# A change to a kernel

A Trainium2 kernel in Tile for eight cores. Each change is traced through the code before it is run; then its result is given, and at the end why.

## The inputs

From the reference program:

~~~python
D_MODEL = 1024
BATCH = 1
SEQ = 1024
DEPTH = 1
N_MIXERS = 2
MLSTM_HEADS = 4
MLSTM_DQK = D_MODEL // (2 * MLSTM_HEADS)
MLSTM_DV = D_MODEL // MLSTM_HEADS
MLSTM_QK = MLSTM_HEADS * MLSTM_DQK
MLSTM_V = MLSTM_HEADS * MLSTM_DV
MLSTM_IN = 2 * MLSTM_QK + 2 * MLSTM_V + 2 * MLSTM_HEADS
CHUNK = 64
SCONV_WIDTH = D_MODEL
CONV_K = 3
D_FF = 2816
EPS = 1e-6
kernel_name = "xlstm_shortconv_convffn_hybrid"
_drawn_inputs = setup_float32
def setup_float32(seed: int = 0) -> dict:
    key = jax.random.key(0)
    ks = jax.random.split(key, 24)
    f32 = jnp.float32
    def nrm(k, shape, scale):
        return jax.random.normal(k, shape, f32) * scale
    def gain(k, shape):
        return 1.0 + 0.02 * jax.random.normal(k, shape, f32)
    b_i = 0.1 * jax.random.normal(ks[3], (MLSTM_HEADS,), f32)
    b_f = 3.0 + 0.5 * jax.random.normal(ks[4], (MLSTM_HEADS,), f32)
    return {
        "x": jax.random.normal(ks[0], (BATCH, SEQ, D_MODEL), f32),
        "l0_norm_mix": gain(ks[1], (D_MODEL,)),
        "l0_mlstm_w_in": nrm(ks[2], (D_MODEL, MLSTM_IN), D_MODEL ** -0.5),
        "l0_mlstm_b_gates": jnp.concatenate([b_i, b_f]),
        "l0_mlstm_head_norm": gain(ks[5], (MLSTM_HEADS, MLSTM_DV)),
        "l0_mlstm_w_out": nrm(ks[6], (MLSTM_V, D_MODEL), MLSTM_V ** -0.5),
        "l0_norm_ffn": gain(ks[7], (D_MODEL,)),
        "l0_ffn_w_up": nrm(ks[8], (D_MODEL, 2 * D_FF), D_MODEL ** -0.5),
        "l0_ffn_conv_w": nrm(ks[9], (CONV_K, 2 * D_FF), CONV_K ** -0.5),
        "l0_ffn_conv_b": nrm(ks[10], (2 * D_FF,), 0.02),
        "l0_ffn_w_down": nrm(ks[11], (D_FF, D_MODEL), D_FF ** -0.5),
        "l1_norm_mix": gain(ks[12], (D_MODEL,)),
        "l1_sconv_w_in": nrm(ks[13], (D_MODEL, 3 * SCONV_WIDTH), D_MODEL ** -0.5),
        "l1_sconv_conv_w": nrm(ks[14], (CONV_K, SCONV_WIDTH), CONV_K ** -0.5),
        "l1_sconv_conv_b": nrm(ks[15], (SCONV_WIDTH,), 0.02),
        "l1_sconv_w_out": nrm(ks[16], (SCONV_WIDTH, D_MODEL), SCONV_WIDTH ** -0.5),
        "l1_norm_ffn": gain(ks[17], (D_MODEL,)),
        "l1_ffn_w_up": nrm(ks[18], (D_MODEL, 2 * D_FF), D_MODEL ** -0.5),
        "l1_ffn_conv_w": nrm(ks[19], (CONV_K, 2 * D_FF), CONV_K ** -0.5),
        "l1_ffn_conv_b": nrm(ks[20], (2 * D_FF,), 0.02),
        "l1_ffn_w_down": nrm(ks[21], (D_FF, D_MODEL), D_FF ** -0.5),
        "final_norm": gain(ks[22], (D_MODEL,)),
    }
def setup_float32(seed=0):
    import zlib
    import numpy as np
    out = dict(_drawn_inputs(seed))
    spreads = {}
    factors = {'l0_mlstm_head_norm': 5.104,
     'l0_norm_ffn': 4.199,
     'l0_ffn_conv_b': 4.31,
     'final_norm': 2.818}
    for name, (base, spread) in spreads.items():
        noise = np.random.default_rng([zlib.crc32(name.encode()), seed]).standard_normal(out[name].shape)
        drawn = base * np.exp(spread * noise) if base else spread * noise
        out[name] = __import__('jax').numpy.asarray(drawn.astype(out[name].dtype))
    for name, factor in factors.items():
        out[name] = (out[name] * factor).astype(out[name].dtype)
    return out
def setup_inputs():
    return {k: jnp.asarray(v).astype(jnp.bfloat16) for k, v in setup_float32(0).items()}
~~~

## The kernel

This version passes the check below. Parts that the changes do not touch are left out, as marked.

~~~python
from concourse import mybir, bass
from concourse.libnrt import PhysicalAddress, get_dma_mask_from_physical, logical_to_physical_core_id
from concourse.masks import make_identity
BF = mybir.dt.bfloat16
F32 = mybir.dt.float32
ALU = mybir.AluOpType
ACT = mybir.ActivationFunctionType
EPS = 1e-6
FF = 2816
Q = FF // 4
def input_shard_spec():
    quarter = ("core_b", "hbm")
    return {"x": (None, "core_a", None), "l0_mlstm_head_norm": (quarter, None)}
def _arms(tc):
    for arm in tc.SwitchCoreId([mybir.EngineType.Pool], n=512):
        lg = arm.logical
        base = lg - lg % 8
        phys = [logical_to_physical_core_id(base + r, arm.node_id_4, trn_type="TRN2") for r in range(8)]
        yield lg % 8, phys
def _send(tc, cc, sem, plan):
    for r, phys in _arms(tc):
        todo = plan(r)
        taken = 0
        transfers = []
        for dst_rank, n_eng, pieces in todo:
            legal = get_dma_mask_from_physical(phys[r], phys[dst_rank]) & ~taken
            engines = [e for e in range(16) if legal >> e & 1][:n_eng]
            assert len(engines) == n_eng
            mask = sum(1 << e for e in engines)
            taken |= mask
            pa = PhysicalAddress.from_phys(phys[dst_rank])
            transfers.append(bass.RemoteDMATransfer(
                dma_engine_mask=mask,
                pieces=[([src], [bass.Dst(dst, rid=pa.rid, pnc=pa.pnc, write_sem=sem.sem)]) for src, dst in pieces],
            ))
        if transfers:
            cc.remote_dma_fused(transfers)
def kernel(tc, ins, outs):
    nc = tc.nc
    out = outs[0]
    x = ins["x"]
    w_in = ins["l0_mlstm_w_in"]
    w_up = ins["l0_ffn_w_up"]
    w_down = ins["l0_ffn_w_down"]
    V, S, G, T, Y = nc.vector, nc.scalar, nc.gpsimd, nc.tensor, nc.sync
    with (
        tc.sbuf_pool(name="const", bufs=1) as cp,
        tc.sbuf_pool(name="work", bufs=2) as wk,
        tc.psum_pool(name="ps", bufs=8) as pp,
    ):
        def ps(name="ps"):
            return pp.tile([128, 512], F32, name=name, tag="ps")
        xr = cp.tile([128, 4, 1024], BF, name="xr", tag="A1")
# ... lines 54 to 68 stand in the diff
        stR = cp.tile([128, 260], BF, name="stR")
        hsR = [cp.tile([128, 4, 2, 64], BF, name=f"hsR{j}") for j in range(2)]
        x2R = [cp.tile([128, 4, 8, 64], BF, name=f"x2R{j}") for j in range(2)]
        haR = cp.tile([128, 16], BF, name="haR")
        acR = [cp.tile([128, 22, 64], BF, name=f"acR{j}") for j in range(2)]
        gaR = [cp.tile([128, 4, 1024], BF, name=f"gaR{j}") for j in range(2)]
        shared = [stR[:], haR[:]] + [t[:] for t in hsR + x2R + acR + gaR]
        idb = cp.tile([128, 128], BF, name="idb")
        make_identity(nc, idb[:])
        idf = cp.tile([128, 128], F32, name="idf")
        make_identity(nc, idf[:])
        onesf = cp.tile([128, 128], F32, name="onesf")
        V.memset(onesf[:], 1.0)
        onesn = cp.tile([128, 128], BF, name="onesn")
        V.memset(onesn[:], 1.0 / 1024.0)
        zrow = cp.tile([128, 512], BF, name="zrow")
        V.memset(zrow[:], 0.0)
        triu = cp.tile([128, 128], F32, name="triu")
        G.affine_select(out=triu[:], in_=onesf[:], pattern=[[1, 128]], compare_op=ALU.is_ge, fill=0.0, base=0, channel_multiplier=-1)
        nflag = cp.tile([128, 8], F32, name="nflag")
# ... lines 89 to 121 stand in the diff
            V.tensor_copy(wup[0:1, lo:lo + 4, 0:769:768], gate.rearrange("p (k c) -> p k c", k=4))
            for k in range(lo, lo + 4):
                Y.dma_start(out=wup[:, k, 0:Q], in_=uv[:, k, bass.ds(hq * Q, Q)])
                Y.dma_start(out=wup[:, k, Q + 64:2 * Q], in_=uv[:, k, bass.ds(hq * Q + FF, 640)])
            if lo == 0:
                Y.dma_start(out=wup[:, :, Q:Q + 64], in_=uv[:, :, bass.ds(hq * Q + (FF + 640), 64)])
        cw = cp.tile([44, 128], BF, name="cw")
        cwd = ins["l0_ffn_conv_w"].rearrange("t (g c) -> t g c", g=2)
        cbd = ins["l0_ffn_conv_b"].rearrange("(g c) -> g c", g=2)
        for g in range(2):
            for t in range(4):
                src = cwd[t, g] if t < 3 else cbd[g]
                Y.dma_start(out=cw[t * 10 + g * 5:t * 10 + g * 5 + 5, :], in_=src[bass.ds(hq * Q, 640)].rearrange("(i c) -> i c", c=128))
            Y.dma_start(out=cw[40:43, g * 64:g * 64 + 64], in_=cwd[:, g, bass.ds(hq * Q + 640, 64)])
            Y.dma_start(out=cw[43:44, g * 64:g * 64 + 64], in_=cbd[g:g + 1, bass.ds(hq * Q + 640, 64)])
        wdn = cp.tile([128, 22, 1024], BF, name="wdn")
        def load_down(hs, gate):
            V.tensor_copy(wdn[0:1, hs[0] * 5:hs[-1] * 5 + 5, 0:1], gate[:, 0:5 * len(hs)].unsqueeze(2))
            for h in hs:
                for i in range(5):
                    Y.dma_start(out=wdn[:, h * 5 + i, :], in_=w_down[h * Q + i * 128:h * Q + i * 128 + 128, :])
                p0 = (h % 2) * 64
                Y.dma_start(out=wdn[p0:p0 + 64, 20 + h // 2, :], in_=w_down[h * Q + 640:h * Q + 704, :])
        with tc.collective(replica_groups=[list(range(8))], shared_outs=shared, sems=16) as cc, tc.manual_schedule():
            sems = list(cc.sems)
            def warm(n):
                wp = ps("wp")
# ... lines 149 to 158 stand in the diff
            st = cp.tile([128, 260], BF, name="st")
            V.memset(st[:, 257:258], 0.0)
            lf = cp.tile([128, 5], F32, name="lf")
            V.memset(lf[:, 4:5], 0.0)
            lfp = cp.tile([128, 5], F32, name="lfp")
            V.memset(lfp[:, 0:1], 0.0)
            ssq = cp.tile([128, 4], F32, name="ssq")
            xg = cp.tile([128, 8, 512], BF, name="xg", tag="A2")
            gz = pp.tile([128, 4, 8], F32, name="gz", tag="ps")
            def blk(a):
                return slice(a * 128, a * 128 + 128)
# ... lines 170 to 175 stand in the diff
                pt = pp.tile([128, 8, 128], BF, name="pt", tag="ps")
                pt3 = pt
                if a == 3:
                    pt3 = pp.tile([128, 8, 128], BF, name="pt", tag="ps")
                for k in range(8):
                    T.transpose((pt if k < 5 else pt3)[:, k, :], xr[:, a, k * 128:(k + 1) * 128], idb[:])
                nv = 8 if a < 3 else 5
                if a == 3:
                    r = cp.tile([128, 4], F32, name="r")
                    rsqrt(r[:], ssq[:], 128)
                V.tensor_tensor(out=xg[:, 0:nv, blk(a)], in0=pt[:, 0:nv], in1=gcol[:, 0:nv].unsqueeze(2).to_broadcast([128, nv, 128]), op=ALU.mult)
                for k in range(nv, 8):
# ... lines 188 to 219 stand in the diff
            nb = cp.tile([128, 5], F32, name="nb")
# ... lines 221 to 235 stand in the diff
            kv_evict(1)
            V.tensor_tensor(out=st[:, 258:260].bitcast(F32), in0=mx[:, 0:1], in1=nb[:, 4:5], op=ALU.subtract)
            ws = cp.tile([128, 4], F32, name="ws")
            S.activation(ws[:], gs[:], ACT.Exp, bias=mx[:, 1:2])
            kw = cp.tile([128, 4, 128], BF, name="kw")
            def weigh(c):
                V.tensor_scalar(out=kw[:, c, :], in0=kr[:, c, :], scalar1=ws[:, c:c + 1], scalar2=None, op0=ALU.mult)
            kv(3, full)
            weigh(0)
            weigh(1)
            kv_evict(2)
            weigh(2)
# ... lines 248 to 253 stand in the diff
                    lo = max(t0, c * 128)
                    n = t0 + 256 - lo
                    dm = cp.tile([128, n], BF, name=f"dm{j}{c}")
                    S.activation(dm[:], mbc[:, lo:lo + n], ACT.Exp, bias=gs[:, c:c + 1], scale=-1.0)
                    if c >= 2 * j:
                        G.affine_select(out=dm[:, 0:128], in_=dm[:, 0:128], pattern=[[1, 128]], compare_op=ALU.is_ge, fill=0.0, base=0, channel_multiplier=-1)
                    dms[j, c] = (dm, lo, n)
            stp = ps("stp")
            kT = cp.tile([128, 512], BF, name="kT")
            pkt = pp.tile([128, 512], BF, name="pkt", tag="ps")
            mcp = ps("mcp")
            mcol = cp.tile([128, 4], F32, name="mcol")
            for c in range(4):
                if c == 3:
                    for a in range(4):
                        T.transpose(pkt[:, blk(a)], kr[:, a, :], idb[:])
                    for a in range(2):
                        T.matmul(mcp[:, a:a + 1], lhsT=mbc[0:1, blk(a)], rhs=onesf[0:1, 0:1], start=True, stop=True)
                T.matmul(stp[:, 0:256], lhsT=kw[:, c, :], rhs=vau[:, c, :], start=(c == 0), stop=(c == 3))
            for c in range(4):
                T.matmul(stp[:, 256:257], lhsT=kw[:, c, :], rhs=onec[:], start=(c == 0), stop=(c == 3))
            for a in range(2, 4):
                T.matmul(mcp[:, a:a + 1], lhsT=mbc[0:1, blk(a)], rhs=onesf[0:1, 0:1], start=True, stop=True)
            S.copy(st[:, 0:257], stp[:, 0:257])
            _send(tc, cc, sems[0], lambda q: [((q + 4) % 8, 8, [(st[:], stR[:])])])
            decay(0)
            load_up(0, st[0:1, 0:8])
            V.tensor_copy(mcol[:], mcp[:, 0:4])
            V.tensor_scalar(out=rq[:, 0:4], in0=r[:], scalar1=float(128 ** -0.5), scalar2=None, op0=ALU.mult)
            V.tensor_scalar(out=rq[:, 4:8], in0=r[:], scalar1=0.5, scalar2=None, op0=ALU.mult)
            qT = cp.tile([128, 512], BF, name="qT")
            def queries(v):
                pq = ps("pq")
# ... lines 287 to 296 stand in the diff
            nqs = {}
            scs = []
# ... lines 299 to 330 stand in the diff
                for c in range(a + 1):
                    p, lo = pT[j, c]
# ... lines 333 to 359 stand in the diff
                V.scalar_tensor_tensor(out=sc[:, 2:4], in0=sc[:, 0:2], scalar=-1.0, in1=em, op0=ALU.mult, op1=ALU.max)
                V.tensor_tensor(out=sc[:, 2:4], in0=sc[:, 0:2], in1=sc[:, 2:4], op=ALU.max)
                V.reciprocal(out=sc[:, 4:6], in_=sc[:, 2:4])
            def mix_den2(j):
                sc = scs[j]
                V.tensor_tensor(out=sc[:, 6:8], in0=sc[:, 4:6], in1=sc[:, 4:6], op=ALU.mult)
                V.tensor_tensor(out=sc[:, 8:10], in0=sc[:, 10:12], in1=sc[:, 6:8], op=ALU.mult)
                V.tensor_scalar(out=sc[:, 8:10], in0=sc[:, 8:10], scalar1=EPS, scalar2=None, op0=ALU.add)
            def mix_pow(j):
                sc = scs[j]
# ... lines 370 to 379 stand in the diff
            def heads(j):
                for u in range(2):
                    tp = pp.tile([128, 2, 128], BF, name="tp", tag="ps")
                    for v in range(2):
                        T.transpose(tp[:, v, :], hgs[j, u][:, v * 128:(v + 1) * 128], idb[:])
                    src = tp[:].rearrange("p v (q t) -> p q v t", q=2)
                    if u == 0:
                        S.copy(hsT[j][:, 0:2], src)
                    else:
                        V.tensor_copy(hsT[j][:, 2:4], src)
                _send(tc, cc, sems[1 + j], lambda q, j=j: [
                    ((q // 4) * 4 + (q + i) % 4, 4, [(hsT[j][:, (q + i) % 4], hsR[j][:, q % 4])]) for i in range(4)])
            x2t = cp.tile([128, 2, 8, 64], F32, name="x2t", tag="A3")
            x2 = [x2t[:, j] for j in range(2)]
            x2nt = cp.tile([128, 2, 8, 64], BF, name="x2nt", tag="A4")
            x2n = [x2nt[:, j] for j in range(2)]
            sqs, xgs, rps, r2s = {}, {}, {}, {}
            xbs = {}
            def out_proj(j, half):
                if half == 0:
                    cc.wait_inc(sems[1 + j], 16, acquire=[hsR[j][:]])
                    sqs[j] = wk.tile([128, 8, 64], BF, name="sq", tag="sq")
                    xgs[j] = wk.tile([128, 8, 64], F32, name="xgf", tag="xgf", bufs=1)
                xb = pp.tile([128, 4, 64], F32, name="xb", tag="ps")
                xbs[j, half] = xb
                d0 = half * 4
                for d in range(4):
                    for k in range(8):
                        T.matmul(xb[:, d, :], lhsT=wout[:, k, (d0 + d) * 128:(d0 + d + 1) * 128], rhs=hsR[j][:, k // 2, k % 2, :], start=(k == 0), stop=(k == 7))
            def out_ev(j, half):
                d0 = half * 4
                dd = slice(d0, d0 + 4)
                xb = xbs[j, half]
                V.tensor_tensor(out=x2[j][:, dd], in0=xb[:], in1=xT[:, j, dd], op=ALU.add)
                S.activation(sqs[j][:, dd], x2[j][:, dd], ACT.Square)
                G.tensor_tensor(out=xgs[j][:, dd], in0=x2[j][:, dd], in1=gcol[:, 8 + d0:12 + d0].unsqueeze(2).to_broadcast([128, 4, 64]), op=ALU.mult)
            r2s = {}
            def ffn_norm1(j):
                rps[j] = ps("rp")
                for d in range(8):
                    T.matmul(rps[j][0:64, 0:1], lhsT=sqs[j][:, d, :], rhs=onesn[:, 0:1], start=(d == 0), stop=(d == 7))
                r2s[j] = wk.tile([64, 1], F32, name="r2", tag="r2")
                rsqrt(r2s[j][:], rps[j][0:64, 0:1], 64)
            def ffn_norm2(j):
                T.matmul(rps[j][:, 64:128], lhsT=r2s[j][:].to_broadcast([64, 128]), rhs=idf[0:64, 0:64], start=True, stop=True)
                V.tensor_tensor(out=x2n[j], in0=xgs[j][:], in1=rps[j][:, 64:128].unsqueeze(1).to_broadcast([128, 8, 64]), op=ALU.mult)
                if j == 1:
                    V.tensor_copy(hal[:], x2n[1][:, :, 62:64])
                    hal2 = hal[:].rearrange("p k t -> p (k t)")
                    _send(tc, cc, sems[5], lambda q: [
                        (4 - (q // 4) * 4 + i, 2, [(hal2, haR[:])]) for i in range(4)] if q % 4 == 3 else [])
                _send(tc, cc, sems[3 + j], lambda q, j=j: [
                    ((q // 4) * 4 + (q + i) % 4, 4, [(x2n[j], x2R[j][:, q % 4])]) for i in range(4)])
            xT = cp.tile([128, 2, 8, 64], BF, name="xT")
            def own_rows(j):
# ... lines 435 to 485 stand in the diff
            mix_den(1)
            out_proj(0, 1)
            out_ev(0, 1)
# ... lines 489 to 501 stand in the diff
            V.tensor_copy(cwf[:, :, 0:10], cpp[:, 0:40].rearrange("p (t i) -> p t i", t=4))
            V.tensor_copy(cwf[:, :, 10:11], cpp[:, 40:44].unsqueeze(2))
            def wtile(k, i):
                c = i * 128 if i < 5 else 640 if i == 10 else 768 + (i - 5) * 128
                return wup[:, k, c:c + 128]
            pS = cp.tile([128, 11, 2 + 512], BF, name="pS", tag="A1")
            act2 = cp.tile([128, 2, 4, 6, 64], BF, name="act2", tag="A2")
            act = [act2[:, j] for j in range(2)]
            order = [0, 5, 1, 6, 2, 7, 3, 8, 4, 9, 10]
            us = {}
            def up(j, i):
                pu = ps("pu")
                for k in range(8):
                    T.matmul(pu[:, 0:256], lhsT=wtile(k, i), rhs=x2R[j][:, :, k, :], start=(k == 0), stop=(k == 7))
                S.copy(pS[:, i, 2 + j * 256:258 + j * 256], pu[:, 0:256])
                u = wk.tile([128, 256], BF, name="u", tag="u", bufs=12)
                S.activation(u[:], pu[:, 0:256], ACT.Identity, scale=cwf[:, 2, i:i + 1], bias=cwf[:, 3, i:i + 1])
                us[j, i] = u
            def glu_silu(j, i, gg, vv, lo):
                sg = wk.tile([128, 256], BF, name="sg", tag="sg", bufs=3)
                S.activation(sg[lo:128, :], gg, ACT.Silu)
                E = V if j == 1 and i == 4 else G
                E.tensor_tensor(out=act[j][lo:128, :, i, :], in0=sg[lo:128, :].rearrange("p (q t) -> p q t", q=4), in1=vv.rearrange("p (q t) -> p q t", q=4), op=ALU.mult)
            def conv(j, i):
                u = us[j, i]
                lo = 2 - 2 * j
                o = j * 256 + lo
                n = 256 - lo
                for t in (1, 0):
                    V.scalar_tensor_tensor(out=u[:, lo:256], in0=pS[:, i, o + t:o + t + n], scalar=cwf[:, t, i:i + 1], in1=u[:, lo:256], op0=ALU.mult, op1=ALU.add)
                return u
            def conv_head():
                hd = cp.tile([128, 11, 2], F32, name="hd")
                hu = cp.tile([128, 11, 2], F32, name="hu")
                def tap(t):
                    return cwf[:, t, :].unsqueeze(2).to_broadcast([128, 11, 2])
                V.tensor_tensor(out=hd[:], in0=pS[:, :, 2:4], in1=tap(2), op=ALU.mult)
                V.tensor_tensor(out=hd[:], in0=hd[:], in1=tap(3), op=ALU.add)
                for t in range(2):
                    V.tensor_tensor(out=hu[:], in0=pS[:, :, t:t + 2], in1=tap(t), op=ALU.mult)
                    V.tensor_tensor(out=hd[:], in0=hd[:], in1=hu[:], op=ALU.add)
                hs = cp.tile([128, 6, 2], F32, name="hsg")
                S.activation(hs[:, 0:5, :], hd[:, 0:5, :], ACT.Silu)
                S.activation(hs[64:128, 5, :], hd[0:64, 10, :], ACT.Silu)
                return hd, hs
            def head_glu(hd, hs):
                V.tensor_tensor(out=act[0][:, 0, 0:5, 0:2], in0=hs[:, 0:5, :], in1=hd[:, 5:10, :], op=ALU.mult)
                V.tensor_tensor(out=act[0][64:128, 0, 5, 0:2], in0=hs[64:128, 5, :], in1=hd[64:128, 10, :], op=ALU.mult)
            def glu(j, i):
                if i < 5:
                    ug, uv2, lo = conv(j, i), conv(j, 5 + i), 0
                    gg, vv = ug[:], uv2[:]
                else:
                    um, lo = conv(j, 10), 64
                    gg, vv = um[0:64, :], um[64:128, :]
                return gg, vv, lo
            def exch(j):
                def plan(q):
                    h = q % 4
                    p0 = (h % 2) * 64
                    todo = []
                    for i in range(4):
                        d = (h + i) % 4
                        todo.append(((q // 4) * 4 + d, 4, [
                            (act[j][:, d, 0:5, :], acR[j][:, h * 5:h * 5 + 5, :]),
                            (act[j][64:128, d, 5, :], acR[j][p0:p0 + 64, 20 + h // 2, :]),
                        ]))
# ... lines 569 to 579 left out
            for step in range(6):
                for u, i in enumerate(order[2 * step + 2:2 * step + 4]):
                    up(0, i)
                    if step == 0:
                        (ffn_norm1, ffn_norm2)[u](1)
# ... lines 585 to 589 left out
                if step == 2:
                    cc.wait_inc(sems[5], 2, acquire=[haR[:]])
                    haz = cp.tile([128, 8, 2], BF, name="haz")
                    V.tensor_scalar(out=haz[:].rearrange("p k t -> p (k t)"), in0=haR[:], scalar1=flag[:], scalar2=None, op0=ALU.mult)
            php = pp.tile([128, 11, 2], F32, name="php", tag="ps")
            for i in range(11):
                for k in range(8):
                    T.matmul(php[:, i, :], lhsT=wtile(k, i), rhs=haz[:, k, :], start=(k == 0), stop=(k == 7))
# ... lines 598 to 620 left out
            def down(j, ds):
                yb = ps("yb")
                w = len(ds)
                yv = yb[:, 0:w * 64].rearrange("p (d t) -> p d t", d=w)
                for u, d in enumerate(ds):
                    for k in range(22):
                        T.matmul(yv[:, u, :], lhsT=wdn[:, k, d * 128:(d + 1) * 128], rhs=acR[j][:, k, :], start=(k == 0), stop=(k == 21))
                dd = slice(ds[0], ds[0] + w)
                V.tensor_tensor(out=x3[j][:, dd], in0=yv, in1=x2[j][:, dd], op=ALU.add)
                S.activation(sq3[j][:, dd], x3[j][:, dd], ACT.Square)
                V.tensor_tensor(out=x3g[j][:, dd], in0=x3[j][:, dd], in1=gcol[:, 16 + ds[0]:16 + ds[0] + w].unsqueeze(2).to_broadcast([128, w, 64]), op=ALU.mult)
            def finish(j):
                rp = ps("rp")
                for d in range(8):
                    T.matmul(rp[0:64, 0:1], lhsT=sq3[j][:, d, :], rhs=onesn[:, 0:1], start=(d == 0), stop=(d == 7))
                r3 = wk.tile([64, 1], F32, name="r3", tag="r3")
                rsqrt(r3[:], rp[0:64, 0:1], 64)
                xts = [pp.tile([64, 512], BF, name="xt", tag="ps") for _ in range(2)]
                for d in range(8):
                    T.transpose(xts[d // 4][:, (d % 4) * 128:(d % 4) * 128 + 128], x3g[j][:, d, :], idb[:])
                fo = wk.tile([64, 1024], BF, name="fo", tag="fo", bufs=1)
                S.activation(fo[:, 0:512], xts[0][:], ACT.Copy, scale=r3[:])
                V.tensor_scalar(out=fo[:, 512:1024], in0=xts[1][:], scalar1=r3[:], scalar2=None, op0=ALU.mult)
                for q, phys in _arms(tc):
# ... lines 645 to 649 left out
                    cc.remote_dma_fused([bass.RemoteDMATransfer(dma_engine_mask=mask, srcs=[fo[:]], dsts=[
                        bass.Dst(gaR[j][p0:p0 + 64, q % 4, :], rid=pa.rid, pnc=pa.pnc, write_sem=sems[8 + 2 * j + q // 4].sem)])])
# ... lines 652 to 654 left out
                for half in range(2):
                    for lo in (0, 2):
                        t0 = half * 512 + j * 256 + lo * 64
                        Y.dma_start(out=out[0, t0:t0 + 128, :].rearrange("(q t) d -> t q d", q=2), in_=gaR[j][half * 64:half * 64 + 64, lo:lo + 2])
# ... lines 659 to 668 left out
~~~

## The check

Each version is built for the chip and then run in the instruction-level simulator with its race detector on. The run must end, and the outputs must be finite and agree with the reference within bounds. A version can fail by a data race, a semaphore race, a deadlock, NaN or inf, wrong values, a read of memory that it has not written, or a refusal by the build. The simulator fills memory that was never written with NaN and refuses most reads of bytes that still belong to an earlier tile. Tile gives a tile its slot at its first write; tiles of one tag take their slots in the order in which the code first writes them, while other ready work may be reordered; a deadlock over slots is found when the kernel is built. The race detector takes semaphore waits and drains, with what follows from them, as order. Queue order serves between TensorE's matmuls and transposes, except in the row-tile case below; on another engine it does not order a compute instruction's write after an earlier compute instruction's read, whatever the distance. It also counts as data races, when nothing orders them, two engines on one PSUM bank and 32-partition quadrant, reads included; two matmuls from different row tiles of one tiling mode into one bank and quadrant; and two Pool instructions in which different Q7 cores both read or both write the same 16 partitions, the cores being counted from each operand's start partition. A wait on an engine's compute instruction covers its earlier compute instructions. Most reads of SBUF or PSUM bytes last written under another tensor's name are refused, padding included.

## Change 1, to the kernel above

~~~diff
--- before.py
+++ after.py
@@ -54,15 +54,17 @@
         nhalf = cp.tile([128, 4], F32, name="nhalf")
         V.memset(nhalf[:], -0.5)
         rq = cp.tile([128, 8], F32, name="rq")
+        grw = cp.tile([8, 128], BF, name="grw")
+        S.dma_start(out=grw[:], in_=ins["l0_norm_mix"].rearrange("(k p) -> k p", p=128))
         S.activation(rq[0:1, 0:1], nhalf[0:1, 0:1], ACT.Softplus)
-        grw = cp.tile([24, 128], BF, name="grw")
-        S.dma_start(out=grw[0:8, :], in_=ins["l0_norm_mix"].rearrange("(k p) -> k p", p=128))
-        S.dma_start(out=grw[8:16, :], in_=ins["l0_norm_ffn"].rearrange("(k p) -> k p", p=128))
-        S.dma_start(out=grw[16:24, :], in_=ins["final_norm"].rearrange("(k p) -> k p", p=128))
         for a in range(4):
             Y.dma_start(out=xr[:, a, :], in_=x[0, a * 128:(a + 1) * 128, :])
-        pid = nc.partition_id()
-        hq = pid % 4
+        wv = w_in.rearrange("(k p) c -> p k c", p=128)
+        wg = cp.tile([128, 8, 8], BF, name="wg")
+        Y.dma_start(out=wg[:], in_=wv[:, :, 3072:3080])
+        hq = nc.sync.partition_id() % 4
+        pidv = nc.vector.partition_id()
+        hv = pidv % 4
         def rsqrt(dst, src, n):
             V.tensor_scalar(out=dst, in0=src, scalar1=EPS, scalar2=None, op0=ALU.add)
             G.tensor_tensor(out=dst, in0=dst, in1=nhalf[0:n, 0:dst.shape[1]], op=ALU.pow)
@@ -89,33 +91,33 @@
         V.memset(nflag[:, 0:4], 0.0)
         V.memset(nflag[:, 4:8], 1.0)
         flag = cp.tile([128, 1], F32, name="flag")
-        V.tensor_copy(flag[:], nflag[:, bass.ds(pid, 1)])
+        V.tensor_copy(flag[:], nflag[:, bass.ds(pidv, 1)])
         for g in gaR:
             G.memset(g[:], 0.0)
-        wv = w_in.rearrange("(k p) c -> p k c", p=128)
-        wg = cp.tile([128, 8, 8], BF, name="wg")
-        S.dma_start(out=wg[:], in_=wv[:, :, 3072:3080])
-        bgb = cp.tile([128, 8], BF, name="bgb")
-        S.dma_start(out=bgb[:], in_=ins["l0_mlstm_b_gates"][:].partition_broadcast(128))
-        hnb = cp.tile([128, 256], BF, name="hnb")
-        S.dma_start(out=hnb[:], in_=ins["l0_mlstm_head_norm"][0].partition_broadcast(128))
         wkv = cp.tile([128, 8, 384], BF, name="wkv", tag="A3")
         for lo in (0, 4):
             k = slice(lo, lo + 4)
             Y.dma_start(out=wkv[:, k, 0:128], in_=wv[:, k, bass.ds(hq * 128 + 512, 128)])
             Y.dma_start(out=wkv[:, k, 128:384], in_=wv[:, k, bass.ds(hq * 256 + 1024, 256)])
+        bgb = cp.tile([128, 8], BF, name="bgb")
+        Y.dma_start(out=bgb[:], in_=ins["l0_mlstm_b_gates"][:].partition_broadcast(128))
         wq = cp.tile([128, 8, 128], BF, name="wq", tag="A6")
         Y.dma_start(out=wq[:], in_=wv[:, :, bass.ds(hq * 128, 128)])
         wo = cp.tile([128, 8, 256], BF, name="wo", tag="A5")
         for lo in (0, 4):
             k = slice(lo, lo + 4)
             Y.dma_start(out=wo[:, k, :], in_=wv[:, k, bass.ds(hq * 256 + 2048, 256)])
+        hnb = cp.tile([128, 256], BF, name="hnb")
+        Y.dma_start(out=hnb[:], in_=ins["l0_mlstm_head_norm"][0].partition_broadcast(128))
         xo = cp.tile([64, 2, 1024], BF, name="xo")
         for j in range(2):
             Y.dma_start(out=xo[:, j, :], in_=x[0, bass.ds(hq * 64 + j * 256, 64), :])
         wout = cp.tile([128, 8, 1024], BF, name="wout")
         for k in range(8):
             Y.dma_start(out=wout[:, k, :], in_=ins["l0_mlstm_w_out"][k * 128:(k + 1) * 128, :])
+        grf = cp.tile([16, 128], BF, name="grf")
+        Y.dma_start(out=grf[0:8, :], in_=ins["l0_norm_ffn"].rearrange("(k p) -> k p", p=128))
+        Y.dma_start(out=grf[8:16, :], in_=ins["final_norm"].rearrange("(k p) -> k p", p=128))
         wup = cp.tile([128, 8, 2 * Q], BF, name="wup")
         uv = w_up.rearrange("(k p) c -> p k c", p=128)
         def load_up(lo, gate):
@@ -149,10 +151,10 @@
                 for _ in range(n):
                     T.matmul(wp[:], lhsT=zrow[:, 0:128], rhs=zrow[:], start=True, stop=True)
             warm(8)
-            gps = pp.tile([128, 24], BF, name="gps", tag="ps")
-            T.transpose(gps[:], grw[:], idb[0:24, 0:24])
+            gps = pp.tile([128, 8], BF, name="gps", tag="ps")
+            T.transpose(gps[:], grw[:], idb[0:8, 0:8])
             gcol = cp.tile([128, 24], F32, name="gcol")
-            V.tensor_copy(gcol[:], gps[:])
+            V.tensor_copy(gcol[:, 0:8], gps[:])
             hn5 = cp.tile([128, 256], BF, name="hn5")
             onec = cp.tile([128, 1], BF, name="onec")
             V.memset(onec[:], 1.0)
@@ -170,6 +172,17 @@
             def gate_proj(a):
                 for k in range(8):
                     T.matmul(gz[:, a, :], lhsT=xg[:, k, blk(a)], rhs=wg[:, k, :], start=(k == 0), stop=(k == 7))
+            vau = cp.tile([128, 4, 256], BF, name="vau")
+            kr = cp.tile([128, 4, 128], BF, name="kr")
+            pks = {}
+            def kv(a, ks):
+                if a not in pks:
+                    pks[a] = ps("pk")
+                for k in ks:
+                    T.matmul(pks[a][:, 0:384], lhsT=xg[:, k, blk(a)], rhs=wkv[:, k, :], start=(k == 0), stop=(k == 7))
+            def kv_evict(a):
+                V.tensor_scalar(out=kr[:, a, :], in0=pks[a][:, 0:128], scalar1=r[:, a:a + 1], scalar2=None, op0=ALU.mult)
+                S.activation(vau[:, a, :], pks[a][:, 128:384], ACT.Copy, scale=r[:, a:a + 1])
             for a in range(4):
                 junk = wk.tile([128, 1024], BF, name="junk", tag="junk", bufs=1)
                 S.activation(junk[:], xr[:, a, :], ACT.Square, scale=1.0 / 32.0, accum_out=ssq[:, a:a + 1])
@@ -188,32 +201,23 @@
                     S.activation(xg[:, k, blk(a)], pt3[:, k, :], ACT.Copy, scale=gcol[:, k:k + 1])
                 if a:
                     gate_proj(a - 1)
-                    if a > 1:
-                        warm(3)
+                if a > 1:
+                    kv(0, range(4 * a - 8, 4 * a - 4))
             gate_proj(3)
-            vau = cp.tile([128, 4, 256], BF, name="vau")
-            kr = cp.tile([128, 4, 128], BF, name="kr")
-            pks = {}
-            def kv(a, ks):
-                if a not in pks:
-                    pks[a] = ps("pk")
-                for k in ks:
-                    T.matmul(pks[a][:, 0:384], lhsT=xg[:, k, blk(a)], rhs=wkv[:, k, :], start=(k == 0), stop=(k == 7))
-            def kv_evict(a):
-                V.tensor_scalar(out=kr[:, a, :], in0=pks[a][:, 0:128], scalar1=r[:, a:a + 1], scalar2=None, op0=ALU.mult)
-                S.activation(vau[:, a, :], pks[a][:, 128:384], ACT.Copy, scale=r[:, a:a + 1])
             full = range(8)
             bgf = cp.tile([128, 8], F32, name="bgf")
             V.tensor_copy(bgf[:], bgb[:])
-            V.tensor_scalar(out=hn5[:], in0=hnb[:], scalar1=0.5, scalar2=None, op0=ALU.mult)
             zb = cp.tile([128, 4, 8], F32, name="zb")
             V.tensor_tensor(out=zb[:], in0=gz[:], in1=r[:].unsqueeze(2).to_broadcast([128, 4, 8]), op=ALU.mult)
-            V.tensor_tensor(out=zb[:], in0=zb[:], in1=bgf[:].unsqueeze(1).to_broadcast([128, 4, 8]), op=ALU.add)
-            li = zb[:, :, bass.ds(hq, 1)]
-            S.activation(lf[:, 0:4].unsqueeze(2), zb[:, :, bass.ds(hq + 4, 1)], ACT.Softplus, scale=-1.0)
+            z2 = cp.tile([128, 4, 2], F32, name="z2")
+            V.tensor_tensor(
+                out=z2[:].unsqueeze(3), in0=zb[:].rearrange("p a (g h) -> p a g h", g=2)[:, :, :, bass.ds(hv, 1)],
+                in1=bgf[:].rearrange("p (g h) -> p g h", g=2)[:, :, bass.ds(hv, 1)].unsqueeze(1).to_broadcast([128, 4, 2, 1]), op=ALU.add)
+            li = z2[:, :, 0:1]
+            S.activation(lf[:, 0:4].unsqueeze(2), z2[:, :, 1:2], ACT.Softplus, scale=-1.0)
             S.activation(rq[0:1, 0:1], nhalf[0:1, 0:1], ACT.Exp)
             V.tensor_tensor_scan(out=lfp[:, 1:5], data0=zrow[:, 0:4], data1=lf[:, 0:4], initial=0.0, op0=ALU.add, op1=ALU.add)
-            kv(0, full)
+            kv(1, full)
             bps = ps("bps")
             T.matmul(bps[:, 0:5], lhsT=triu[:], rhs=lf[:], start=True, stop=False)
             T.matmul(bps[:, 0:5], lhsT=onesf[:], rhs=lfp[:], start=False, stop=True)
@@ -221,15 +225,14 @@
             V.tensor_copy(nb[:], bps[:, 0:5])
             gs = cp.tile([128, 4], F32, name="gs")
             V.tensor_tensor(out=gs[:].unsqueeze(2), in0=li, in1=nb[:, 0:4].unsqueeze(2), op=ALU.add)
-            kv(1, range(0, 4))
+            kv(2, range(0, 3))
             gbc = ps("gbc")
             for c in range(4):
                 T.matmul(gbc[:, blk(c)], lhsT=gs[:, c:c + 1].to_broadcast([128, 128]), rhs=idf[:], start=True, stop=True)
-            kv(1, range(4, 8))
+            kv(2, range(3, 8))
             kv_evict(0)
             mbc = cp.tile([128, 512], F32, name="mbc", tag="A4")
             V.tensor_tensor_scan(out=mbc[:], data0=zrow[:], data1=gbc[:], initial=-3.0e38, op0=ALU.add, op1=ALU.max)
-            kv(2, full)
             mx = cp.tile([128, 2], F32, name="mx")
             V.tensor_scalar(out=mx[:, 0:1], in0=mbc[:, 511:512], scalar1=0.0, scalar2=None, op0=ALU.max)
             V.tensor_scalar(out=mx[:, 1:2], in0=mx[:, 0:1], scalar1=-1.0, scalar2=None, op0=ALU.mult)
@@ -248,6 +251,14 @@
             kv_evict(3)
             weigh(3)
             dms = {}
+            def decay1(c):
+                lo = max(256, c * 128)
+                n = 512 - lo
+                dm = cp.tile([128, n], BF, name=f"dm1{c}")
+                S.activation(dm[:], mbc[:, lo:lo + n], ACT.Exp, bias=gs[:, c:c + 1], scale=-1.0)
+                if c >= 2:
+                    G.affine_select(out=dm[:, 0:128], in_=dm[:, 0:128], pattern=[[1, 128]], compare_op=ALU.is_ge, fill=0.0, base=0, channel_multiplier=-1)
+                dms[1, c] = (dm, lo, n)
             def decay(j):
                 t0 = j * 256
                 for c in range(2 * j + 2):
@@ -287,10 +298,9 @@
                 h2 = slice(v * 256, v * 256 + 256)
                 for k in range(8):
                     T.matmul(pq[:, 0:256], lhsT=wq[:, k, :], rhs=xg[:, k, h2], start=(k == 0), stop=(k == 7))
-                V.tensor_copy(qT[:, h2], pq[:, 0:256])
-            queries(0)
+                return lambda: V.tensor_copy(qT[:, h2], pq[:, 0:256])
             S.copy(kT[:], pkt[:])
-            decay(1)
+            V.tensor_scalar(out=hn5[:], in0=hnb[:], scalar1=0.5, scalar2=None, op0=ALU.mult)
             hsT = [cp.tile([128, 4, 2, 64], BF, name=f"hsT{j}") for j in range(2)]
             og = cp.tile([128, 4, 256], BF, name="og")
             pT = {}
@@ -299,32 +309,37 @@
             for j in range(2):
                 scs.append(cp.tile([128, 16], F32, name=f"sc{j}"))
             sps = {}
-            def scores(j, part=None):
+            def scores(j):
                 for c in range(2 * j + 2):
                     dm, lo, n = dms[j, c]
-                    if part != 1:
-                        sps[j, c] = ps("sp")
-                        T.matmul(sps[j, c][:, 0:n], lhsT=kT[:, blk(c)], rhs=qT[:, lo:lo + n], start=True, stop=True)
-                    if part is None or (part == 0) == (c < 1):
-                        p = cp.tile([128, n], BF, name=f"pT{j}{c}")
-                        V.tensor_tensor(out=p[:], in0=sps[j, c][:, 0:n], in1=dm[:], op=ALU.mult)
-                        pT[j, c] = (p, lo)
+                    sps[j, c] = ps("sp")
+                    T.matmul(sps[j, c][:, 0:n], lhsT=kT[:, blk(c)], rhs=qT[:, lo:lo + n], start=True, stop=True)
+            def scores_ev(j, c):
+                dm, lo, n = dms[j, c]
+                p = cp.tile([128, n], BF, name=f"pT{j}{c}")
+                V.tensor_tensor(out=p[:], in0=sps[j, c][:, 0:n], in1=dm[:], op=ALU.mult)
+                pT[j, c] = (p, lo)
             ths = {}
             def ogate(a):
                 po = ps("po")
                 for k in range(8):
                     T.matmul(po[:, 0:256], lhsT=xg[:, k, blk(a)], rhs=wo[:, k, :], start=(k == 0), stop=(k == 7))
-                th = wk.tile([128, 256], BF, name="th", tag="th", bufs=4)
-                S.activation(th[:], po[:, 0:256], ACT.Tanh, scale=rq[:, 4 + a:5 + a])
-                ths[a] = th
+                def ev():
+                    th = wk.tile([128, 256], BF, name="th", tag="th", bufs=4)
+                    S.activation(th[:], po[:, 0:256], ACT.Tanh, scale=rq[:, 4 + a:5 + a])
+                    ths[a] = th
+                return ev
             def ogate_ev(a):
                 V.scalar_tensor_tensor(out=og[:, a, :], in0=ths[a][:], scalar=1.0, in1=hn5[:], op0=ALU.add, op1=ALU.mult)
             dns = {}
+            def nq_new(a):
+                if a % 2 == 0:
+                    dns[a // 2] = pp.tile([128, 4], F32, name="dn", tag="ps")
+                nqs[a] = ps("nq")
             def intra(a):
                 j, u = a // 2, a % 2
-                if u == 0:
-                    dns[j] = pp.tile([128, 4], F32, name="dn", tag="ps")
-                nqs[a] = ps("nq")
+                if a not in nqs:
+                    nq_new(a)
                 for c in range(a + 1):
                     p, lo = pT[j, c]
                     T.matmul(nqs[a][:, 0:256], lhsT=p[:, a * 128 - lo:a * 128 - lo + 128], rhs=vau[:, c, :], start=(c == 0), stop=(c == a))
@@ -333,27 +348,28 @@
                     T.matmul(dns[j][:, u:u + 1], lhsT=p[:, a * 128 - lo:a * 128 - lo + 128], rhs=onec[:], start=(c == 0), stop=(c == a))
             def inter(a):
                 j, u = a // 2, a % 2
+                if a not in nqs:
+                    nq_new(a)
                 T.matmul(nqs[a][:, 256:512], lhsT=qT[:, blk(a)], rhs=cin[:, 0:256], start=True, stop=True)
                 T.matmul(dns[j][:, 2 + u:3 + u], lhsT=qT[:, blk(a)], rhs=cin[:, 256:257], start=True, stop=True)
             hh = {}
-            def mix(j):
+            tms = {}
+            def mix_tm(a):
+                tms[a] = wk.tile([128, 256], F32, name="tm", tag="tm")
+                S.activation(tms[a][:], nqs[a][:, 256:512], ACT.Copy, scale=ab[:, 4 + a:5 + a])
+            def mix_h(a):
+                sc = scs[a // 2]
+                u = a % 2
+                hh[a] = wk.tile([128, 256], F32, name="hs", tag="hs", bufs=4)
+                V.scalar_tensor_tensor(out=hh[a][:], in0=nqs[a][:, 0:256], scalar=ab[:, a:a + 1], in1=tms[a][:], op0=ALU.mult, op1=ALU.add)
+                jk = wk.tile([128, 256], BF, name="jk", tag="jk")
+                S.activation(jk[:], hh[a][:], ACT.Square, scale=1.0 / 16.0, accum_out=sc[:, 10 + u:11 + u])
+            def mix_dn(j):
                 sc = scs[j]
                 al, be = ab[:, 2 * j:2 * j + 2], ab[:, 4 + 2 * j:6 + 2 * j]
-                tms = []
-                for u in range(2):
-                    a = 2 * j + u
-                    tm = wk.tile([128, 256], F32, name="tm", tag="tm")
-                    S.activation(tm[:], nqs[a][:, 256:512], ACT.Copy, scale=ab[:, 4 + a:5 + a])
-                    tms.append(tm)
                 V.tensor_tensor(out=sc[:, 0:2], in0=dns[j][:, 0:2], in1=al, op=ALU.mult)
                 V.tensor_tensor(out=sc[:, 2:4], in0=dns[j][:, 2:4], in1=be, op=ALU.mult)
                 V.tensor_tensor(out=sc[:, 0:2], in0=sc[:, 0:2], in1=sc[:, 2:4], op=ALU.add)
-                for u in range(2):
-                    a = 2 * j + u
-                    hh[a] = wk.tile([128, 256], F32, name="hs", tag="hs", bufs=4)
-                    V.scalar_tensor_tensor(out=hh[a][:], in0=nqs[a][:, 0:256], scalar=ab[:, a:a + 1], in1=tms[u][:], op0=ALU.mult, op1=ALU.add)
-                    jk = wk.tile([128, 256], BF, name="jk", tag="jk")
-                    S.activation(jk[:], hh[a][:], ACT.Square, scale=1.0 / 16.0, accum_out=sc[:, 10 + u:11 + u])
             def mix_den(j):
                 sc = scs[j]
                 em = ea[:, 8 + 2 * j:10 + 2 * j]
@@ -370,10 +386,11 @@
                 G.tensor_tensor(out=sc[:, 12:14], in0=sc[:, 8:10], in1=nhalf[:, 0:2], op=ALU.pow)
             tps = {}
             hgs = {}
+            def gated_sc(j):
+                sc = scs[j]
+                V.tensor_tensor(out=sc[:, 14:16], in0=sc[:, 12:14], in1=sc[:, 4:6], op=ALU.mult)
             def gated(j, u):
                 sc = scs[j]
-                if u == 0:
-                    V.tensor_tensor(out=sc[:, 14:16], in0=sc[:, 12:14], in1=sc[:, 4:6], op=ALU.mult)
                 hg = wk.tile([128, 256], BF, name="hg", tag="hg")
                 V.scalar_tensor_tensor(out=hg[:], in0=hh[2 * j + u][:], scalar=sc[:, 14 + u:15 + u], in1=og[:, 2 * j + u, :], op0=ALU.mult, op1=ALU.mult)
                 hgs[j, u] = hg
@@ -435,51 +452,80 @@
                 xp = pp.tile([128, 8, 64], BF, name="xp", tag="ps")
                 for k in range(8):
                     T.transpose(xp[:, k, :], xo[:, j, k * 128:(k + 1) * 128], idb[0:64, 0:64])
-                S.copy(xT[:, j], xp[:])
-            own_rows(0)
+                return lambda: S.copy(xT[:, j], xp[:])
+            qe0 = queries(0)
+            qe0()
+            po0 = ogate(0)
             scores(0)
+            for c in range(2):
+                decay1(c)
+            po0()
+            for c in range(2, 4):
+                decay1(c)
+            scores_ev(0, 0)
+            po1 = ogate(1)
             intra(0)
-            intra(1)
             cc.wait_inc(sems[0], 8, acquire=[stR[:]])
             cin = cp.tile([128, 257], BF, name="cin")
             m_in = cp.tile([128, 1], F32, name="m_in")
             mt = cp.tile([128, 4], F32, name="mt")
             ea = cp.tile([128, 12], F32, name="ea")
+            scores_ev(0, 1)
             V.tensor_tensor(out=m_in[:], in0=stR[:, 258:260].bitcast(F32), in1=flag[:], op=ALU.mult)
-            V.tensor_scalar(out=cin[:], in0=stR[:, 0:257], scalar1=flag[:], scalar2=None, op0=ALU.mult)
             V.tensor_scalar(out=mt[:], in0=mcol[:], scalar1=m_in[:], scalar2=None, op0=ALU.max)
             V.tensor_tensor(out=ea[:, 0:4], in0=mcol[:], in1=mt[:], op=ALU.subtract)
             V.tensor_scalar(out=ea[:, 4:8], in0=mt[:], scalar1=-1.0, scalar2=m_in[:], op0=ALU.mult, op1=ALU.add)
             V.scalar_tensor_tensor(out=ea[:, 8:12], in0=mt[:], scalar=-1.0, in1=nb[:, 0:4], op0=ALU.mult, op1=ALU.add)
+            V.tensor_scalar(out=cin[:], in0=stR[:, 0:257], scalar1=flag[:], scalar2=None, op0=ALU.mult)
             S.activation(ea[:], ea[:], ACT.Exp)
+            po1()
             ab = cp.tile([128, 8], F32, name="ab")
             V.tensor_tensor(out=ab[:].rearrange("p (u c) -> p u c", u=2), in0=ea[:, 0:8].rearrange("p (u c) -> p u c", u=2), in1=rq[:, 0:4].unsqueeze(1).to_broadcast([128, 2, 4]), op=ALU.mult)
+            intra(1)
             inter(0)
             inter(1)
-            mix(0)
-            ogate(0)
-            ogate(1)
-            queries(1)
+            mix_tm(0)
+            mix_tm(1)
+            qe1 = queries(1)
+            xe0 = own_rows(0)
+            xe1 = own_rows(1)
+            po2 = ogate(2)
+            ogate_ev(0)
+            mix_h(0)
+            mix_h(1)
+            mix_dn(0)
             mix_den(0)
+            S.activation(rq[0:1, 0:1], nhalf[0:1, 0:1], ACT.Silu)
+            qe1()
             mix_den2(0)
             mix_pow(0)
-            ogate_ev(0)
             ogate_ev(1)
-            scores(1, 0)
+            gated_sc(0)
             gated(0, 0)
             gated(0, 1)
-            ogate(2)
+            scores(1)
+            inter(2)
+            inter(3)
+            xe0()
             heads(0)
-            S.activation(rq[0:1, 0:1], nhalf[0:1, 0:1], ACT.Silu)
-            ogate(3)
             load_up(4, hsT[0][0:1, 0, 0, 0:8])
-            scores(1, 1)
+            po2()
+            po3 = ogate(3)
+            po3()
+            mix_tm(2)
+            mix_tm(3)
+            xe1()
+            for c in range(4):
+                scores_ev(1, c)
             intra(2)
             intra(3)
-            inter(2)
-            inter(3)
-            mix(1)
-            own_rows(1)
+            ogate_ev(2)
+            mix_h(2)
+            mix_h(3)
+            mix_dn(1)
+            gps2 = pp.tile([128, 16], BF, name="gps2", tag="ps")
+            T.transpose(gps2[:], grf[:], idb[0:16, 0:16])
+            V.tensor_copy(gcol[:, 8:24], gps2[:])
             hal = cp.tile([128, 8, 2], BF, name="hal")
             out_proj(0, 0)
             out_ev(0, 0)
@@ -489,13 +535,12 @@
             mix_den2(1)
             ffn_norm1(0)
             mix_pow(1)
-            ogate_ev(2)
             ogate_ev(3)
+            ffn_norm2(0)
+            gated_sc(1)
             gated(1, 0)
-            ffn_norm2(0)
             gated(1, 1)
             heads(1)
-            warm(6)
             cpp = pp.tile([128, 44], BF, name="cpp", tag="ps")
             T.transpose(cpp[:], cw[:], idb[0:44, 0:44])
             cwf = cp.tile([128, 4, 11], F32, name="cwf")
~~~

### Trace

1. The hunks in order.
 - `grw` shrinks to 8 rows. `wg` moves to queue Y. `hq` becomes `nc.sync.partition_id() % 4`, and `pidv`/`hv` come from the vector engine.
 - `flag` indexes by `pidv`. `bgb` and `hnb` load on Y, and a new `grf` [16,128] loads on Y.
 - `gps` becomes [128,8] and fills `gcol[:, 0:8]`.
 - `kv` and `kv_evict` are defined earlier. `kv(0, …)` runs inside the loop over `a`, and `warm(3)` goes.
 - `z2` [128,4,2] replaces the slices of `zb`.
 - `kv` calls for a=1 and a=2 shift. `decay1(c)` is added.
 - `queries`, `ogate` and `own_rows` return their evictions as closures.
 - `scores` is split into `scores`/`scores_ev`, `nq_new` is added, and `mix` is split into `mix_tm`, `mix_h`, `mix_dn`. `gated_sc` is split off.
 - The main sequence is reordered, `gps2` fills `gcol[:, 8:24]`, and `warm(6)` goes.

2. Register users. `bass.ds(hq …)` appears in `Y.dma_start` lines: `wkv`, `wq`, `wo`, `xo`, `wup`, `cw`. `pidv` and `hv` appear in `V.tensor_copy(flag…)` and the `z2` add. The old `li`/`S.activation` uses of `hq` on zb are gone: Softplus now reads the static `z2[:, :, 1:2]`. Every printed use sits on the engine that owns the value.

3. Gate indices. `zb` as `p a (g h)`, g=2, is [128,4,2,4]; the slice `bass.ds(hv, 1)` gives [128,4,2,1]. g=0 reads column hv and g=1 reads column 4+hv, which are the old `hq` and `hq + 4`. `bgf` gives [128,2,1], then [128,1,2,1] broadcast to [128,4,2,1]. The output `z2[:].unsqueeze(3)` matches, and `li` is [128,4,1] as the `gs` add needs. All operands are in SBUF. The values are unchanged.

4. Does anything read `gcol[:, 8:24]` unwritten? `V.tensor_copy(gcol[:, 0:8], gps[:])` precedes the `xg` multiplies, which use columns 0 to 7. The first reader of 8 and up is `out_ev(0, 0)` with `gcol[:, 8:12]`, written just after `V.tensor_copy(gcol[:, 8:24], gps2[:])`. `grf` rows 0:8 hold norm_ffn and 8:16 hold final_norm, so the columns land as before. `grf` is queued on Y ahead of the gated `wup` loads, so it does not wait on them.

5. `kv` in the loop. At a=2, `range(0, 4)` runs with start at k=0; at a=3, `range(4, 8)` runs with stop at k=7. It reads `xg` block 0, written at a=0. Between them `gate_proj(2)` writes `gz`, another bank, so the open group of pk0 keeps its bits. `kv(2)` splits 0..2 and 3..7, with `gbc` in its own bank between. `kv_evict` needs `r`, set at a=3; its first call comes later. Live banks here stay under eight: gz, pk0, pk1, bps, pk2, gbc.

6. `decay1`: c=0,1 give lo=256, n=256; c=2 n=256; c=3 lo=384, n=128. These are `decay(1)`'s numbers, and the names `dm10`–`dm13` do not meet `dm00`, `dm01`. `scores_ev(1, c)` reads them much later.

7. Query columns. `qe0()` writes `qT[:, 0:256]`; `scores(0)`, `inter(0)` and `inter(1)` read only those. `qe1()` precedes `scores(1)`, `inter(2)` and `inter(3)`. Closed.

8. Inter before intra. `inter(2)` puts a complete group in `nqs[2][:, 256:512]`; `intra(2)` later starts one in 0:256. The Trainium skill's PSUM page says a first matmul clears bits over the whole bank but not data, so the finished half survives. `dn1` columns 2, 3 then 0, 1 are separate finished groups as well. `mix_tm(2)` on ScalarE reads the bank that `intra(2)` later writes; the two touch one tile, so Tile orders them by bank. No collision follows.

9. Statistics. `mix_h` fills `sc[:, 10:12]` and `mix_dn` fills 0:4; `mix_den`, `mix_den2`, `mix_pow` and `gated_sc` follow in that order for both j. `ogate_ev(0)`, `(1)` precede `gated(0, 0)` and `gated(0, 1)`; `ogate_ev(2)`, `(3)` precede `gated(1, …)`. The Silu table warm-up overwrites `rq[0,0]`; the last reader of `rq[:, 0:4]` is the `ab` multiply, earlier in the code. `po2` and `po3` read columns 6 and 7 only. `tm` has two slots, and `tms[2]` comes after `mix_h(0)` has read `tms[0]`.

10. PSUM slots in the middle. After `po2 = ogate(2)`: dn0, nq0, nq1, pq1, xp0, xp1, po2 = 7. `mix_h(0)`, `mix_h(1)`, `mix_dn(0)` and `qe1()` free four, leaving xp0, xp1, po2. `scores(1)` adds four, making 7; nq2 makes 8. Then dn1 is the ninth and nq3 the tenth, while `xe0()` and `po2()` stand later in the code. Is that a cycle?

11. Following it: dn1 waits for one release. `xe0` is an ACT copy needing only xp0, already transposed, so it is ready and frees a slot. nq3 waits for a second. In code order ACT next has the `heads(0)` copy, whose `tp` is first written after nq3; but `po2()` needs only the po2 bank, `rq` and a fourth-or-earlier `th` slot, so it is ready. `xe1` is also ready, as are `scores_ev(1, c)`, whose `sp` and `dm` are done. None depends on nq3 or tp. Since other ready work may be reordered, releases exist for nq3, both tp tiles and po3. A cycle arises only if each engine is held strictly to code order, which `tc.manual_schedule()` might suggest; the stated rule for the check is otherwise. This remains the open risk.

12. Semaphores and the exchange. `_send` on `sems[0]` still precedes `cc.wait_inc(sems[0], 8, …)` on every core; counts of 8 and 16 and the other sends are untouched. `load_up(4, …)` follows `heads(0)`, so its gate `hsT[0]` has been written. `xT` halves are written by `xe0` and `xe1` before `out_ev` reads them.

13. Weighing. No wrong index, unwritten read or unordered access was found. The riskiest new place is the ten-deep demand on eight PSUM banks around `inter(2)`/`inter(3)`; `po2()`, `xe0()` and `xe1()`, all independent of the waiting tiles, close it if ready work may move ahead. The forecast is a pass, with a build-time slot deadlock as the main alternative.

Verdict before the run: it passes the check (chance of passing: 68 in 100).

### Result

The version deadlocked.

~~~text
concourse.bass_interp.DeadlockException: Deadlock detected!
Tile nq_1117 (needed by I-1118, InstMatmult from kernel.py::353) is waiting for a slot of tag 'ps' of pool 'ps' (bufs=8); all of that tag's slots are held by dn_1113, nq_1114, po_1069, sp_1105, sp_1107, sp_1109, sp_1111, xp_1060.
If the tiles on a line above must be live at the same time, raise bufs= for their tag or give some of them another tag.
Core 0, ins I-1119, InstMatmult from kernel.py::354 deadlocked waiting for instruction I-1118, InstMatmult from kernel.py::353 to start in instruction I-1119
Core 0, ins I-1122, InstMatmult from kernel.py::401 deadlocked waiting for instruction I-1119, InstMatmult from kernel.py::354 to start in instruction I-1122
Core 0, ins I-1122, InstMatmult from kernel.py::401 deadlocked waiting for instruction I-1118, InstMatmult from kernel.py::353 to start in instruction I-1122
Core 0, ins I-1123, InstMatmult from kernel.py::401 deadlocked waiting for instruction I-1118, InstMatmult from kernel.py::353 to start in instruction I-1123
Core 0, ins I-1123, InstMatmult from kernel.py::401 deadlocked waiting for instruction I-1122, InstMatmult from kernel.py::401 to start in instruction I-1123
Core 0, ins I-1124, InstTensorCopy from kernel.py::404 deadlocked waiting for instruction I-1122, InstMatmult from kernel.py::401 to complete in instruction I-1124
Core 0, ins I-1124, InstTensorCopy from kernel.py::404 deadlocked waiting for instruction I-1123, InstMatmult from kernel.py::401 to complete in instruction I-1124
Core 0, ins I-1124, InstTensorCopy from kernel.py::404 deadlocked waiting for instruction I-1118, InstMatmult from kernel.py::353 to start in instruction I-1124
Core 0, ins I-1126, InstMatmult from kernel.py::401 deadlocked waiting for instruction I-1122, InstMatmult from kernel.py::401 to start in instruction I-1126
Core 0, ins I-1126, InstMatmult from kernel.py::401 deadlocked waiting for instruction I-1123, InstMatmult from /
~~~

## Trying a fix

The message, cut at its end, leaves I-1118 (line 353, the `inter(3)` matmul) without a slot for nq_1117. Eight are held: four `sp` from `scores(1)`, nq_1114 and dn_1113 from `inter(2)`, po_1069 from `ogate(2)`, xp_1060 from `own_rows(1)`. `xe0()` had released the other `xp`. Next in ScalarE's order is the `heads(0)` copy I-1124 (line 404), which needs transposes I-1122 and I-1123, queued behind I-1118. The change put `po2()` and `xe1()` after that copy, and the VectorE evictions `scores_ev(1, c)` after the `heads(0)` VectorE copy. Step 11 let them move ahead; engine order holds them back. In this order and with these eight held, a repair needs one release for nq3 and another for the first `tp` before the copy. Moving both ready ScalarE evictions there keeps the early score and inter matmuls.

~~~diff
--- before.py
+++ after.py
@@ -508,12 +508,12 @@
             inter(3)
             xe0()
+            po2()
+            xe1()
             heads(0)
             load_up(4, hsT[0][0:1, 0, 0, 0:8])
-            po2()
             po3 = ogate(3)
             po3()
             mix_tm(2)
             mix_tm(3)
-            xe1()
             for c in range(4):
                 scores_ev(1, c)
~~~

`xe0()`, `po2()` and `xe1()` depend on no waiting tile, so their slots serve dn1, nq3 and the first `tp`. That makes eight live; the first `tp` copy serves the second `tp`, whose copy serves po3, and `po3()` serves gps2. `th` has four slots, and `tm` is free after `mix_h(0)` and `mix_h(1)`. No semaphore or operand changes. The remaining risk is a later fault that the deadlock hid, likely small since the printed reads are ordered. Chance of passing: 85 in 100.

The patched version passed the check.

The run confirms that slots freed by `po2()` and `xe1()` before `heads(0)` end the deadlock, and no second fault showed; the patched version was not run on a chip. The patch cures the fault for the check. It gives up the late place of those two ScalarE evictions: the first `heads(0)` copy now stands behind both. The split closures and the early `scores(1)`, `inter(2)` and `inter(3)` stay. Speed was not timed.

## Why change 1 failed

The deciding rule is that a slot returns only when its tile's last access, here its reader, has run, and, in the engine order that this build kept, a reader cannot pass an earlier instruction of its own engine that waits for the missing slot. The run bears this out; it fits `tc.manual_schedule()`. Before the change `ogate`, `queries` and `own_rows` evicted at once, and `scores(1, 0)` and `scores(1, 1)` had evicted all four score tiles before `intra(2)` took an `nq`.

On a chip. The build stops while the instructions are being ordered, so no program exists and nothing reaches a chip.

The trace in hindsight. Step 10 counted correctly and asked the right question; step 11 closed it wrongly. It said of `po2()`, `xe1` and `scores_ev(1, c)`: "None depends on nq3 or tp", and let them run ahead because "other ready work may be reordered". Data readiness was tested; the position on the engine was noted for ScalarE ("In code order ACT next has the `heads(0)` copy") and then overridden.

Step 11 itself named strict code order, which `tc.manual_schedule()` "might suggest", as the condition for a cycle, and kept it only as "the open risk". Step 13 repeated the error by counting on `po2()` and `xe1()` to close the demand "if ready work may move ahead" and forecasting a pass. The patched version needs no such move: it writes both ahead of `heads(0)`.

To carry over. When evictions are split off and moved later under `tc.manual_schedule()`, count a slot as free only if its release stands on its engine ahead of every instruction that depends on the waiting tile, whether through data or through the order of instructions on any engine.
